# A change to a kernel

A Trainium2 kernel in raw Bass. Each change is traced through the code before it is run; then its result is given, and at the end why.

## The inputs

From the reference program:

~~~python
D_MODEL = 1024
BATCH = 1
SEQ = 512
DEPTH = 2
DEC_BATCH = 8
DEC_SEQ = 8
PAST_LEN = 1024
PAGE_SIZE = 128
N_EVEN = (DEPTH + 1) // 2
N_ODD = DEPTH // 2
ATT_HEADS = 8
HEAD_DIM = 64
ATT_WIDTH = ATT_HEADS * HEAD_DIM
MOBA_BLOCK = 256
MOBA_TOPK = 3
Q_BLOCK = 128
LRU_WIDTH = 512
LRU_BLOCKS = 8
LRU_BLOCK_DIM = LRU_WIDTH // LRU_BLOCKS
LRU_C = 8.0
CONV_W = 4
EVEN_IN = 3 * ATT_WIDTH + 2 * LRU_WIDTH
EVEN_MIX = ATT_WIDTH + LRU_WIDTH
SSD_INNER = 2 * D_MODEL
SSD_HEAD_DIM = 64
SSD_HEADS = SSD_INNER // SSD_HEAD_DIM
SSD_GROUPS = 8
SSD_HPG = SSD_HEADS // SSD_GROUPS
SSD_STATE = 128
SSD_CHUNK = 128
SSD_CONV_DIM = SSD_INNER + 2 * SSD_GROUPS * SSD_STATE
SSD_IN = SSD_INNER + SSD_CONV_DIM + SSD_HEADS
D_FF = 2816
N_EXPERTS = 8
TOP_K = 2
D_FF_EXPERT = 1408
DN_ALPHA = (2 * DEPTH) ** 0.25
DN_BETA = (8 * DEPTH) ** -0.25
LN_EPS = 1e-5
RMS_EPS = 1e-6
kernel_name = 'moba_rglru_ssd_hybrid_step'
F32 = jnp.float32
~~~

The reference program's inputs, by name, type and shape:

~~~text
x_prompt: float32 [1, 512, 1024]
x_sample: float32 [8, 8, 1024]
cache_k: float32 [1, 80, 128, 8, 64]
cache_v: float32 [1, 80, 128, 8, 64]
page_table: int32 [8, 8]
state_lru_h: float32 [1, 8, 512]
state_lru_conv: float32 [1, 8, 3, 512]
state_ssm: float32 [1, 8, 32, 64, 128]
state_ssd_conv: float32 [1, 8, 3, 4096]
w_in_even: float32 [1, 1024, 2560]
lru_conv_w: float32 [1, 4, 512]
lru_conv_b: float32 [1, 512]
lru_w_a: float32 [1, 8, 64, 64]
lru_b_a: float32 [1, 8, 64]
lru_w_x: float32 [1, 8, 64, 64]
lru_b_x: float32 [1, 8, 64]
lru_lambda: float32 [1, 8, 64]
w_out_even: float32 [1, 1024, 1024]
ssd_w_in: float32 [1, 1024, 6176]
ssd_conv_w: float32 [1, 4, 4096]
ssd_conv_b: float32 [1, 4096]
ssd_dt_bias: float32 [1, 32]
ssd_a_log: float32 [1, 32]
ssd_d: float32 [1, 32]
ssd_norm_g: float32 [1, 2048]
ssd_w_out: float32 [1, 2048, 1024]
ffn_w1: float32 [1, 1024, 2816]
ffn_w3: float32 [1, 1024, 2816]
ffn_w2: float32 [1, 2816, 1024]
moe_router: float32 [1, 1024, 8]
moe_w1: float32 [1, 8, 1024, 1408]
moe_w3: float32 [1, 8, 1024, 1408]
moe_w2: float32 [1, 8, 1408, 1024]
ln_mix_g: float32 [2, 1024]
ln_mix_b: float32 [2, 1024]
ln_ffn_g: float32 [2, 1024]
ln_ffn_b: float32 [2, 1024]
~~~

## The kernel

This version passes the check below. Parts that the changes do not touch are left out, as marked.

~~~python
from contextlib import ExitStack
import numpy as np
import concourse.bass as bass
from concourse import mybir
F32 = mybir.dt.float32
F32R = mybir.dt.float32r
I32 = mybir.dt.int32
ALU = mybir.AluOpType
ACT = mybir.ActivationFunctionType
AX = mybir.AxisListType.X
ds = bass.ds
P = 128
D = 1024
KD = D // P
SEQ, DEC_B, DEC_T = 512, 8, 8
NS = DEC_B * DEC_T
T = SEQ + NS
HALF = T // 2
# ... lines 19 to 30 left out
FF = 2816
SG, SH, SN = 8, 32, 128
XT, BC = 2048 // P, 8
XBC = XT + 2 * BC
SCONV = XBC * P
SIN = 2048 + SCONV + SH
NE, FE, FET = 8, 1408, 1408 // P
ALPHA = float(4 ** 0.25)
LN_EPS, RMS_EPS = 1e-5, 1e-6
NEG = -1e30
SLOTS = 4
KMAX = 11
CW = 2 * P
RAW = 3
# ... lines 45 to 51 left out
C_XBC = C_L2 + KD // 2
C_DT = C_XBC + XBC // 2
C_Z = C_DT + 1
C_L6 = C_Z + XT // 2
C_MOE = C_L6 + KD
PER_E = FET + KD // 2
NSLOT = 6
# ... lines 59 to 62 left out
FROUNDS = FF // FE
# ... lines 64 to 67 left out
        self.eng, self.sem, self.n, self.turn = eng, sem, 0, 0
# ... lines 69 to 79 left out
        self.sem, self.at = sem, {n: i + 1 for i, n in enumerate(names)}
    def __getitem__(self, name):
        return self.at[name]
def build(nc, I, O):
    ctx = ExitStack()
    with ctx:
        def sb(name, shape, dt=F32):
            return ctx.enter_context(nc.sbuf_tensor(name, shape, dt))
        def sem(name):
            return ctx.enter_context(nc.semaphore(name))
        ring = sb("ring", [P, SLOTS, KMAX, CW])
        ring_base = nc.sbuf_base - 4 * SLOTS * KMAX * CW
        xT = sb("xT", [P, KD, T])
# ... lines 93 to 100 left out
        ones = sb("ones", [P, P])
# ... lines 102 to 115 left out
        eps = sb("eps", [P, 2])
        pages = sb("pages", [1, DEC_B * NPAGES], I32)
        stat = sb("stat", [P, 160])
        before = sb("before", [P, P])
# ... lines 120 to 127 left out
        ps = ctx.enter_context(nc.psum_tensor("ps", [P, 8, 512], F32))
        def at(off, *dims):
            n = int(np.prod(dims))
            assert off + n <= ARENA, (off, dims, ARENA)
            v = arena[:, off:off + n]
            if len(dims) == 2:
                return v.rearrange("p (a b) -> p a b", a=dims[0])
            if len(dims) == 3:
                return v.rearrange("p (a b c) -> p a b c", a=dims[0], b=dims[1])
            return v
# ... lines 138 to 168 left out
        w_l2 = at(18688, KD, D)
# ... lines 170 to 174 left out
        qa = [spare(t, 2560, DEC_B // 2, 2, 32) for t in range(AT)]
        xf_h, xf_l = split_at("xf_h", 0, KD, T), split_at("xf_l", 4608, KD, T)
# ... lines 177 to 183 stand in the diff
        acc = at(27648 + 4 * PADT, 2, PADT)
        x_raw = [spare(0, 2048 * n, KD, CW) for n in range(2)]
        SLOT = KMAX * CW
        in_dt = split_spare("in_dt", C_DT % SLOTS, 0, KD, CW)
        xw_h = [split_spare("xw_h0", 0, 4096, KD, P), split_spare("xw_h1", 3, 0, KD, P)]
        xw_l = [split_spare("xw_l0", 3, 1024, KD, P), in_dt[:, :, P:CW]]
        assert C_DT % SLOTS == 2 and 4096 + KD * P <= 2 * SLOT
# ... lines 191 to 194 left out
        dec_m = e_flat[0:NS, 0:256].rearrange("p (h t b) -> p h t b", h=2, t=XT)
# ... lines 196 to 226 left out
        def slot_views(n, where, off, base):
            raw = where[:, off:off + 2048]
            lo = nc.alloc_sbuf_tensor_at(f"blk_lo{n}", [P, 2048], F32R, offset=base + 4 * off)
            hi = nc.alloc_sbuf_tensor_at(f"blk_hi{n}", [P, 2048], F32R, offset=base + 4 * (off + 2048))
# ... lines 231 to 265 left out
        ln_g = [par[:, 1, 48:56], par[:, 1, 80:88], par[:, 1, 56:64], par[:, 1, 88:96]]
        ln_b = [par[:, 1, 64:72], par[:, 1, 96:104], par[:, 1, 72:80], par[:, 1, 104:112]]
# ... lines 268 to 271 left out
        loaded = [sem(f"loaded{s}") for s in range(SLOTS)]
        moe_loaded = [sem(f"moe_loaded{s}") for s in range(RAW)]
        used = sem("used")
# ... lines 275 to 281 left out
        stages = ["l1", "l2", "xb", "z", "l6"]
        first = dict(l1=C_L1, l2=C_L2, xb=C_XBC, dt=C_DT, z=C_Z, l6=C_L6)
        per_unit = dict(l6=2)
        def done(stage, n):
            return SLOTS + first[stage] + per_unit.get(stage, 1) * (n + 1)
# ... lines 287 to 294 stand in the diff
        tp_mm, tp_up, out_mm, out_up = [sem(n) for n in ("tp_mm", "tp_up", "out_mm", "out_up")]
        v_in, v_in_last = [sem(f"v_in{n}") for n in range(2)], [sem(f"v_in_last{n}") for n in range(2)]
# ... lines 297 to 313 left out
        w_hi, w_lo, w_used = sem("w_hi"), sem("w_lo"), sem("w_used")
# ... lines 315 to 336 left out
        def z_bank(t):
            return (0, 2, 6)[t % 3]
        def l2_bank(d):
            b = (0, 4, 6, 2)[d % 4]
            return ps[:, b:b + 2, 0:HALF]
# ... lines 342 to 383 left out
        def _(sp):
# ... lines 385 to 491 left out
            sp.wait_ge(ss_out, 16 * XT)
            sp.wait_ge(y_ok, XT)
            w6 = I["ssd_w_out"][0]
            for m in range(1, NZ + KD):
                j, h = (m - NZ) // 2, (m - NZ) % 2
                if m >= 2:
                    sp.wait_ge(w_lo, LO0 + z_last(m - 2) + 1)
                for dst, src in (pair(w, 0, KD, m * CW) if m < NZ else pair(w6, 8 * h, 8, j * CW))(z_raw[m % 2]):
                    sp.dma_start(dst, src).then_inc(loaded[(C_Z + m) % SLOTS], 16)
            def moe_block(r, e, b):
# ... lines 502 to 506 left out
                else:
# ... lines 508 to 510 left out
                    sp.dma_start(raw[:, 0:m * D].rearrange("p (f n) -> p f n", f=m), w[:, f:f + m, :]).then_inc(here, 16)
# ... lines 512 to 517 stand in the diff
            st = sp.dma_start
            st(O["ssd_conv_prompt"][0, 0], tail_s[0:HIST, :]).then_inc(tl_out, 16)
# ... lines 520 to 525 left out
            st(ln_row_g, I["ln_ffn_g"][1:2, :].broadcast_to([P, D])).then_inc(in_par, 16)
            st(ln_row_b, I["ln_ffn_b"][1:2, :].broadcast_to([P, D])).then_inc(in_par, 16)
# ... lines 528 to 557 left out
        def _(pool):
# ... lines 559 to 618 left out
            pool.wait_ge(free["l1"], 8)
# ... lines 620 to 634 left out
            for t_, pn, sn, out in ((k_tok, "k_prompt", "k_sample", k_out), (v_tok, "v_prompt", "v_sample", v_out)):
                pool.wait_ge(kvt_up, 4 if out is k_out else 8)
                pool.wait_ge(kvt_up_a, 4 if out is k_out else 8)
                st(O[pn][0, 0].rearrange("(c p) h d -> p c (h d)", p=P), t_[:, 0:NCH, :]).then_inc(out, 16)
                st(O[sn][0].rearrange("b t h d -> (b t) (h d)"), t_[0:NS, NCH, :]).then_inc(out, 16)
            for s in range(NA):
# ... lines 641 to 643 left out
                for hh in range(2):
                    rc = stat[:, 144 + 2 * (s % 2) + hh:145 + 2 * (s % 2) + hh]
                    pool.tensor_tensor(pp[s % 2][hh][:, 0:w], pp[s % 2][hh][:, 0:w], rc.broadcast_to([P, w]), ALU.mult).then_inc(pn_ok, 1)
                if s + 4 < NA:
# ... lines 648 to 654 stand in the diff
            def by_sequence(g):
                pool.wait_ge(pre_up, 4 * g + PRE_UP["small"])
# ... lines 657 to 702 left out
            pool.wait_ge(ss_out, 16 * XT)
# ... lines 704 to 707 left out
        def _(pe):
            mmul, tr = pe.matmul, pe.transpose
            pe.sem_inc(used, SLOTS)
            def unit(stage, n, bank, parts, X, M=P):
                pe.wait_ge(free[stage], n + 1)
# ... lines 713 to 715 left out
                for s, v, _, _, _ in parts:
                    pe.wait_ge(s, v)
                tiles = 1 if M < P else 2
                for q, (_, _, slot, k0, nk) in enumerate(parts):
                    for j in range(tiles):
                        for k in range(nk):
                            for h in range(2):
                                last = mmul(ps[0:M, bank + 2 * j + h, 0:HALF], slot[:, k, j * P:j * P + M],
                                            X[:, k0 + k, HALF * h:HALF * (h + 1)],
                                            start=(k0 + k == 0), stop=(k0 + k == total - 1))
# ... lines 726 to 748 stand in the diff
                    pe.wait_ge(xt_up, u - 3)
                for q in range(4):
                    if u < 8:
                        last = tr(ps[0:27, 4 + u % 4, q * P:(q + 1) * P], ssd_tail[:, 4 * u + q, :], ident[:])
                    else:
                        last = tr(ps[0:36, 4 + u % 4, q * P:(q + 1) * P], lru_tail[:, q, :], ident[:])
                last.then_inc(xt_mm, 1)
# ... lines 756 to 776 left out
            pe.wait_ge(free["l1"], 2 + L1_GATES)
# ... lines 778 to 909 left out
            for s in range(NA + 5):
# ... lines 911 to 942 left out
                if pr is not None:
# ... lines 944 to 947 left out
                        l2_half(2, range(4, 8), True, False)
            pe.wait_ge(out_up, len(OUTS))
# ... lines 950 to 958 stand in the diff
                if n >= 2:
                    pe.wait_ge(f_bank, n - 1)
# ... lines 961 to 980 stand in the diff
                for c, (m, c0) in enumerate(CHUNKS):
                    for r in ((0,) if m == P else (0, NS)):
                        last = mmul(ps[r:r + m, 7, c * SH:(c + 1) * SH], xT[:, k, c0:c0 + m], ring[:, C_DT % SLOTS, k, 0:SH],
                                    start=False, stop=(k == KD - 1), skip_group_check=True)
            last.then_inc(pe_step.sem, 1)
            def xb_unit(n, j):
                pe.wait_ge(free["xb"], n + 1)
                if j == 1:
                    pe.wait_ge(dve_step.sem, dve_step["dt_a"])
                for q in range(2):
                    pe.wait_ge(w_lo, 2 * RAW + TILES * FROUNDS + 2 * n + q + 1)
                    for part_, (w, a) in enumerate(((xw_h[q], xs_h), (xw_l[q], xs_h), (xw_h[q], xs_l))):
                        for k in range(KD):
                            if j == 0 and q == 0 and part_ == 0:
                                pe.wait_ge(x_lo, KD + k + 1)
# ... lines 996 to 998 left out
                    last.then_inc(w_used if q == 0 else used, 1)
# ... lines 1000 to 1002 left out
            pe.wait_ge(free["xb"], XU - SLOTS + 1)
# ... lines 1004 to 1132 left out
            pe.wait_ge(y_ok, XT)
            pe.wait_ge(ss_ok, 2 * XT)
# ... lines 1135 to 1142 left out
            def z_products(i, bank, first, final, ready):
                for part_, w in enumerate((wz_h, wz_l, wz_h)):
                    if part_ < 2:
                        pe.wait_ge(w_lo if part_ else w_hi, (LO0 if part_ else HI0) + i + 1)
                    for k in range(KD):
                        x = ready(part_ == 2, k)
                        for h in range(2):
                            last = mmul(ps[:, bank + h, 0:HALF], w[i % 3][:, k, :], x[:, HALF * h:HALF * (h + 1)],
                                        start=(first and part_ == 0 and k == 0), stop=(final and part_ == 2 and k == KD - 1))
                last.then_inc(w_used, 1)
            for i in range(XT):
                def ready(low, k):
                    if i == 0:
                        pe.wait_ge(x_lo if low else x_hi, (2 * KD if low else 0) + k + 1)
                    return (xz_l if low else xz_h)[:, k, :]
                if i >= 3:
                    pe.wait_ge(free["z"], i - 2)
                z_products(i, z_bank(i), True, True, ready)
                if i >= 2 and i % 2 == 0:
                    z_sums(i // 2 - 1)
# ... lines 1163 to 1170 stand in the diff
                            pe.wait_ge(yl_ok if low else yh_ok, 4 * h + k // 2 + 1)
                        return (y_l if low else y_h)[:, 8 * h + k, :]
# ... lines 1173 to 1178 stand in the diff
                pe.wait_ge(ln_out, 2 * KD + k + 1)
                for h in range(2):
                    last = mmul(ps[0:NE, h, 0:HALF], router[:, k, :], xT[:, k, HALF * h:HALF * (h + 1)], start=(k == 0), stop=(k == KD - 1))
            last.then_inc(pe_step.sem, 1)
            def token_rows(n):
                m, c0 = CHUNKS[n // 2]
                pe.wait_ge(xt_up, 9 + n - 3 if n >= 4 else 6 + n)
                for k in range(4):
                    last = tr(ps[0:m, 4 + n % 4, k * P:(k + 1) * P], xT[:, 4 * (n % 2) + k, c0:c0 + m], ident[:])
# ... lines 1188 to 1221 left out
            def up_tile(r, f):
                pe.wait_ge(up_free, FET * r + f + 1)
                for j in range(2):
# ... lines 1225 to 1230 left out
                    _, wh, wl = blk[b % NSLOT]
# ... lines 1232 to 1239 left out
            def down_tile(r, f):
# ... lines 1241 to 1244 left out
                _, wh, wl = blk[b % NSLOT]
# ... lines 1246 to 1279 left out
            for c, (m, c0) in enumerate(CHUNKS):
                if c >= 2:
                    pe.wait_ge(end_dve, END_DVE[f"row{c - 2}"])
                for g in range(2):
                    for q, (u, y) in enumerate(((0, yl_h), (0, yl_l), (1, yl_h), (1, yl_l))):
                        if c == 0:
                            s_ = dve_step if y is yl_l else act_step
                            pe.wait_ge(s_.sem, s_[f"y{'l' if y is yl_l else 'h'}{2 * g + u}"])
# ... lines 1288 to 1290 left out
        def _(act):
# ... lines 1292 to 1307 left out
            ld(shist_in[0:DEC_B * HIST, :], I["state_ssd_conv"][0].rearrange("b t d -> (b t) d")).then_inc(in_par, 16)
            def banks(b):
# ... lines 1310 to 1333 stand in the diff
                    f(tail_s[0:27, u * 512:(u + 1) * 512], ps[0:27, 4 + u % 4, :], ACT.Copy).then_inc(xt_up, 1)
                else:
                    f(tail_l[0:36, :], ps[0:36, 4 + u % 4, :], ACT.Copy).then_inc(xt_up, 1)
# ... lines 1337 to 1339 left out
            def l1(n):
                act.wait_ge(used, done("l1", n))
                f(halves(proj[:, 2 * L1_ORDER[n] + 1, :]), banks(L1_BANK[n] + 2), ACT.Copy).then_inc(free_act1, 1)
# ... lines 1343 to 1345 left out
            f(stat[:, 8:12], stat[:, 4:8], ACT.Exp, scale=-1.0).then_inc(act_step.sem, 1)
            act.wait_ge(dve_step.sem, dve_step["lam_u"])
            f(stat[:, 16:20], stat[:, 12:16], ACT.Ln).then_inc(act_step.sem, 1)
            for n in range(4, L1_GATES):
                l1(n)
            for t in range(LT):
                act.wait_ge(gr_mm, t + 1)
                f(halves(lru_a[:, t * T:(t + 1) * T]), banks(2 * t), ACT.Sigmoid, bias=b_gate[0][:, t:t + 1]).then_inc(gr_ok, 1)
            for t in range(LT):
                act.wait_ge(gi_mm, t + 1)
                f(halves(lru_i[:, t * T:(t + 1) * T]), banks(2 * t), ACT.Sigmoid, bias=b_gate[1][:, t:t + 1]).then_inc(gi_ok, 1)
# ... lines 1357 to 1361 left out
            f(lru_t[:], lru_t[:], ACT.Sqrt).then_inc(act_step.sem, 1)
            def tokens(n):
                act.wait_ge(kvt_tr, n + 1)
                dst = (k_tok if n < 4 else v_tok)
                f(dst[0:NS, NCH, (n % 4) * P:(n % 4 + 1) * P], ps[0:NS, TOK_BANK[n] + 1, 0:P], ACT.Copy).then_inc(kvt_up_a, 1)
# ... lines 1367 to 1413 left out
            def heads_out(pr):
                act.wait_ge(out_mm, OUTS["pv_s", pr] + 1)
                f(o_s[:].rearrange("p b n -> p (b n)"), ps[:, 3, 0:2 * P], ACT.Copy).then_inc(out_up, 1)
            for s in range(NA + 5):
# ... lines 1418 to 1436 left out
                if pr is not None:
# ... lines 1438 to 1440 left out
            act.sem_inc(w_used, RAW)
            def f_round(n):
                u, m = n % TILES, n // 2
                K = KD if u // 2 < FET else FET
                if n % 2 == 0:
# ... lines 1446 to 1455 stand in the diff
                        f_round(u)
                if n % PER_E < FET:
                    act.wait_ge(w_used, RAW + 2 * n + 2)
# ... lines 1459 to 1464 stand in the diff
                    act.wait_ge(loaded[c % SLOTS], 32 * (c // SLOTS + 1 + (c % SLOTS == C_DT % SLOTS)))
                    act.wait_ge(w_used, RAW + TILES * FROUNDS + n)
# ... lines 1467 to 1476 stand in the diff
                act.wait_ge(used, done("xb", n))
                act.wait_ge(cv_y, n + 1)
                b, s = 4 * (j % 2), 2 * (j % 2)
                f(raw[:, s:s + 2, HIST:HIST + HALF], ps[:, b:b + 4:2, 0:HALF], ACT.Copy)
                f(raw[:, s:s + 2, HIST + HALF:HIST + SEQ], ps[:, b + 1:b + 4:2, 0:SEQ - HALF], ACT.Copy)
                for q in range(2):
                    smp = raw[:, s + q, HIST + SEQ:].rearrange("p (b t) -> p b t", t=HIST + DEC_T)
                    last = f(smp[:, :, HIST:], ps[:, b + 1 + 2 * q, SEQ - HALF:HALF].rearrange("p (b t) -> p b t", t=DEC_T), ACT.Copy)
                last.then_inc(free["xb"], 1)
# ... lines 1486 to 1558 left out
            def z_round(i):
# ... lines 1560 to 1563 left out
                f(wz_h[i % 3][:], z_raw[m % 2][:, 0:KD, q * P:(q + 1) * P], ACT.Copy).then_inc(w_hi, 1)
            def z_root(n):
# ... lines 1566 to 1568 left out
                f(halves(z_r), banks(4), ACT.Sqrt, bias=eps[:, 1:2], scale=1.0 / (2 * P)).then_inc(z_rt, 1)
            def y_high(n):
                act.wait_ge(z_ok, n + 1)
                f(y_h[:, 2 * n:2 * n + 2, :], xbc[:, 2 * n:2 * n + 2, :], ACT.Copy).then_inc(yh_ok, 1)
            act.wait_ge(y_ok, XT)
            act.wait_ge(ss_ok, 2 * XT)
            z_round(0)
            for k in range(KD):
                f(xz_h[:, k, :], xT[:, k, :], ACT.Copy).then_inc(x_hi, 1)
            z_round(1)
            act.wait_ge(ss_out, 16 * XT)
            z_round(2)
            for i in range(XT):
                act.wait_ge(w_used, USED0 + i + 1)
                if i >= 2:
                    act.wait_ge(z_gate, i - 1)
                f(halves(z_s[:, i % 2, :]), banks(z_bank(i)), ACT.Silu).then_inc(free["z"], 1)
                z_round(i + 3)
                if i % 2:
# ... lines 1588 to 1593 left out
                    f(z_q[:], xbc[:, 2 * n:2 * n + 2, :], ACT.Square).then_inc(z_sqd, 1)
            y_high(NZ - 2)
            z_root(NZ - 1)
# ... lines 1597 to 1603 stand in the diff
                raw, hi, _ = blk[b % NSLOT]
                act.wait_ge(blk_in[b % NSLOT], 16 * (3 * r + b // NSLOT + 1))
                f(hi[:, 0:width(b)], raw[:, 0:width(b)], ACT.Copy).then_inc(blk_hi, 1)
            def sorted_hi(r):
                act.wait_ge(xg_tr, r + 1)
                for s in range(4):
                    f(xgs[:, 2 * s:2 * s + 2, 0, :], ps[:, s, 0:2 * CAP].rearrange("p (k n) -> p k n", k=2), ACT.Copy).then_inc(xs_hi, 1)
            for n in range(10):
                m = CHUNKS[n // 2][0]
                act.wait_ge(xt_mm, 9 + n + 1)
                f(xt[0:m, n // 2, 512 * (n % 2):512 * (n % 2) + 512], ps[0:m, 4 + n % 4, :], ACT.Copy).then_inc(xt_up, 1)
# ... lines 1615 to 1625 left out
            def hidden_hi(r, v):
                act.wait_ge(hm_ok, FET * r + v + 1)
                f(hs[:, 2 * CAP * v:2 * CAP * v + CAP], e_m[:, v % 2, :], ACT.Copy).then_inc(hh_ok, 1)
            def up_round(r):
                for v in range(FET):
                    act.wait_ge(up_mm, 2 * FET * r + 2 * v + 2)
                    act.wait_ge(up_free, FET * r + v + 2)
                    f(e_l[:], ps[:, 2 * (v % 2):2 * (v % 2) + 2, CAP:2 * CAP], ACT.Copy).then_inc(lc_ok, 1)
# ... lines 1634 to 1662 left out
            for g in range(2):
                for u in range(2):
                    f(yl_h[:, u, 512 * g:512 * g + 512], ps[:, 4 + 2 * u + g, :], ACT.Copy).then_inc(act_step.sem, 1)
            sm, nm, vs, sd = [stat[:, 8 * n:8 * n + 5] for n in range(4)]
            def row_sum(c):
                m = CHUNKS[c][0]
                act.wait_ge(end_dve, END_DVE[f"row{c}"])
                f(junk[c % 2][0:m], xt[0:m, c, :], ACT.Identity, accum_out=sm[0:m, c:c + 1]).then_inc(end_act, 1)
            def row_std(c):
                m = CHUNKS[c][0]
                act.wait_ge(end_dve, END_DVE[f"mean{c}"])
                f(junk[2][0:m], xt[0:m, c, :], ACT.Square, bias=nm[0:m, c:c + 1], accum_out=vs[0:m, c:c + 1]).then_inc(end_act, 1)
                act.wait_ge(end_act, END_ACT[f"std{c}"] - 1)
                f(sd[0:m, c:c + 1], vs[0:m, c:c + 1], ACT.Sqrt, bias=eps[0:m, 0:1], scale=1.0 / D).then_inc(end_act, 1)
# ... lines 1677 to 1682 left out
        def _(dve):
            link = Chain(dve, dve_c)
            tt, tsc, stt, cp = dve.tensor_tensor, dve.tensor_scalar, dve.scalar_tensor_tensor, dve.tensor_copy
            def banks(b):
# ... lines 1687 to 1708 stand in the diff
                cp(xT[:, k, 0:SEQ], ps[:, b, :])
                cp(xT[:, k, SEQ:T], ps[:, b + 1, 0:NS]).then_inc(x_up, 1)
# ... lines 1711 to 1720 left out
            dve.sem_inc(free["l1"], 2)
            def l1(n):
                dve.wait_ge(used, done("l1", n))
                cp(halves(proj[:, 2 * L1_ORDER[n], :]), banks(L1_BANK[n])).then_inc(free["l1"], 1)
# ... lines 1725 to 1727 left out
            dve.wait_ge(free["l1"], 4)
# ... lines 1729 to 1843 left out
            def choose(pr):
# ... lines 1845 to 1861 left out
                tsc(stat[:, 40:44], pen, stat[:, 44:45], None, ALU.add).then_inc(s_bias, 1)
            def normalise_s(pr):
# ... lines 1864 to 1866 left out
                tsc(p_s[pr % 2], p_s[pr % 2], stat[:, 138:139], None, ALU.mult).then_inc(s_pn, 1)
            for s in range(NA + 5):
# ... lines 1869 to 1877 left out
                if back_pr(s) is not None:
# ... lines 1879 to 1881 left out
                if pr is not None:
# ... lines 1883 to 1886 left out
                    turned(s - 1)
                if s < NA and s % 4 == 2:
# ... lines 1889 to 1908 stand in the diff
            for n in range(PER_E * FROUNDS):
                r, v = n // PER_E, n % PER_E
                for u in (2 * n + 3, 2 * n + 4):
                    if u < TILES * FROUNDS:
                        f_rest(u)
                if v < FET:
                    dve.wait_ge(f_silu, FET * r + v + 1)
                    if n:
                        dve.wait_ge(f_hid, FET * r + v)
                    tt(halves(f_m[:]), halves(f_s[:]), banks(4 * (n % 2) + 2), ALU.mult).then_inc(f_bank, 1)
# ... lines 1919 to 1939 stand in the diff
            for hh in range(2):
                r = 64 * hh
                cp(d_exp[r:r + 64, :], d_row[r:r + 64, hh:SH:2])
            link(cp(dt_t[0], ps[:, 7, 0:5 * SH]))
            stt(dt_t[1], dt_t[0], -1.0, dt_t[0], ALU.mult, ALU.max).then_inc(dve_step.sem, 1)
            link(dve.memset(raw[:, :, 0:HIST], 0.0))
            dve.sem_inc(cv_y, 2)
            def conv(n, j):
                dve.wait_ge(free["xb"], n + 3)
# ... lines 1949 to 2102 left out
            def y_rest(n):
                dve.wait_ge(yh_ok, n + 1)
                tt(y_l[:, 2 * n:2 * n + 2, :], xbc[:, 2 * n:2 * n + 2, :], y_h[:, 2 * n:2 * n + 2, :].bitcast(F32), ALU.subtract).then_inc(yl_ok, 1)
# ... lines 2106 to 2110 left out
            dve.wait_ge(ss_out, 16 * XT)
            for k in range(KD):
                dve.wait_ge(x_hi, k + 1)
                tt(xz_l[:, k, :], xT[:, k, :], xz_h[:, k, :].bitcast(F32), ALU.subtract).then_inc(x_lo, 1)
            z_rest(1)
            z_rest(2)
            for i in range(XT):
                v = xbc[:, i, :]
                dve.wait_ge(free["z"], i + 1)
# ... lines 2120 to 2129 left out
            y_rest(NZ - 1)
            for t in range(KD):
# ... lines 2132 to 2141 stand in the diff
            def gw(off, *dims):
                v = g_w[:, off:off + int(np.prod(dims))]
# ... lines 2144 to 2147 left out
            cp(halves(logit_rows[0:NE, :]), ps[0:NE, 0:2, 0:HALF]).then_inc(dve_step.sem, 1)
# ... lines 2149 to 2170 left out
            tt(g_w[:, 255:260], best[:, 1], best[:, 0], ALU.subtract).then_inc(dve_step.sem, 1)
# ... lines 2172 to 2204 left out
            def blk_rest(r, b):
                raw, hi, lo = blk[b % NSLOT]
# ... lines 2207 to 2342 left out
    arrays, I, O = {}, {}, {}
# ... lines 2344 to 2346 left out
        I[name] = nc.dram_tensor("in_" + name, a.shape, mybir.dt.from_np(a.dtype), kind="ExternalInput").ap()
# ... lines 2348 to 2352 left out
~~~

## The check

Each version is built for the chip and then run in the instruction-level simulator with its race detector on. The run must end, and the outputs must be finite and agree with the reference within bounds. A version can fail by a data race, a semaphore race, a deadlock, NaN or inf, wrong values, a read of memory that it has not written, or a refusal by the build. The simulator fills memory that was never written with NaN and refuses most reads of bytes that still belong to an earlier tile.

## Change 1, to the kernel above

~~~diff
--- before.py
+++ after.py
@@ -177,7 +177,13 @@
         hid_h, hid_l = split_at("hid_h", 9216, FET, T), split_at("hid_l", 15552, FET, T)
         fw_h, fw_l = split_at("fw_h", 21888, RAW, KMAX, P), split_at("fw_l", 26112, RAW, KMAX, P)
         f_s, f_m = at(30336, T), at(30912, T)
-        ln_mem = [(at(b, KD, T), at(b + 4608, T), at(b + 5184, T)) for b in (15552, 0, 15552, 15552)]
+        ln_sqs = [[at(T * k, T) for k in range(KD)], [at(T * k, T) for k in range(KD)],
+                  [at(22528 + T * k, T) for k in range(6)] + [at(21312 + T * k, T) for k in range(2)]]
+        ln_sum, ln_shift, ln_sqsum, ln_std_t, ln_rstd, ln_mean = [
+            [at(off, T) for off in offs] for offs in (
+                (4608, 4608, 18432), (10368, 6912, 19008), (5184, 5184, 19584),
+                (10944, 7488, 20160), (9216, 5760, 20736), (9792, 6336, 8192))]
+        LN_K, LN_S, LN_Q = (2, 6, 4), (0, 0, 0), (4, 2, 2)
         xbc = at(0, XBC, T)
         xs_h, xs_l = split_at("xs_h", 18432, KD, T), split_at("xs_l", 23040, KD, T)
         raw = at(27648, 4, PADT)
@@ -287,8 +293,14 @@
         free = {s: sem(f"free_{s}") for s in stages}
         free_act1 = sem("free_act1")
         f_bank, f_silu, f_hid, x_lo = sem("f_bank"), sem("f_silu"), sem("f_hid"), sem("x_lo")
-        ln_ready = sem("ln_ready")
-        ln_mu, ln_c, ln_sq, ln_var, ln_std, ln_n, ln_out = [sem(f"ln_{n}") for n in ("mu", "c", "sq", "var", "std", "n", "out")]
+        ln_c, ln_sq, ln_d, ln_n, ln_hi, ln_out = [sem(f"ln_{n}") for n in ("c", "sq", "d", "n", "hi", "out")]
+        ln_dve, ln_pe, ln_act = [sem(f"ln_{n}") for n in ("dve", "pe", "act")]
+        def by_dve(n, what):
+            return 6 * n + ("sum4", "shift", "sum6", "sq6", "mean", "var").index(what) + 1
+        def by_pe(n, what):
+            return 3 * n + ("first", "mean", "sq").index(what) + 1
+        def by_act(n, what):
+            return 2 * n + ("mean2", "std").index(what) + 1
         gr_mm, gr_ok, gi_mm, gi_ok = [sem(n) for n in ("gr_mm", "gr_ok", "gi_mm", "gi_ok")]
         kvt_tr, kvt_up, kvt_up_a, k_out, v_out = [sem(n) for n in ("kvt_tr", "kvt_up", "kvt_up_a", "k_out", "v_out")]
         qz_ok, sc_mm, mx_ok, ex_ok, rc_ok, pn_ok = [sem(n) for n in ("qz_ok", "sc_mm", "mx_ok", "ex_ok", "rc_ok", "pn_ok")]
@@ -512,6 +524,7 @@
             sp.wait_ge(fs_out, 16 * SG)
             sp.wait_ge(ss_out, 16 * XT)
             sp.wait_ge(w_used, USED0 + NZT)
+            sp.wait_ge(ln_dve, by_dve(2, "sq6"))
             for b in range(NSLOT):
                 moe_block(0, 0, b)
             sp.wait_ge(xt_up, 9)
@@ -648,7 +661,7 @@
                     pool.wait_ge(pn_ok, 2 * s + 2)
                     pool.wait_ge(sc_mm, s + 1)
                     q_zeroed(s + 4)
-            pool.wait_ge(ln_ready, 1)
+            pool.wait_ge(used, done("l2", 3))
             link(pool.memset(blank[:], 0.0))
             pool.dma_start(XG.rearrange("(n p) d -> p n d", p=P), blank[:].unsqueeze(1).broadcast_to([P, ROWS // P, D])).then_inc(blank_out, 16)
             pool.dma_start(YG.rearrange("(n p) d -> p n d", p=P), blank[:].unsqueeze(1).broadcast_to([P, ROWS // P, D])).then_inc(blank_out, 16)
@@ -726,23 +739,31 @@
                     last.then_inc(used, 1)
             def part(c, i=0, k0=0, nk=KD):
                 return (loaded[c % SLOTS], 32 * (c // SLOTS + 1 + i), ring[:, c % SLOTS], k0, nk)
+            def column_sums(bank, v, start, stop):
+                for h in range(2):
+                    last = mmul(ps[:, bank + h, 0:HALF], ones[:], v[:, HALF * h:HALF * (h + 1)], start=start, stop=stop)
+                return last
+            def ln_first_mean(n):
+                pe.wait_ge(ln_dve, by_dve(n, "sum4"))
+                column_sums(LN_K[n], ln_sum[n], True, True).then_inc(ln_pe, 1)
             def layer_norm(n):
-                sq = ln_mem[n][0]
-                pe.wait_ge(ln_ready, n + 1)
-                for k in range(KD):
-                    for h in range(2):
-                        last = mmul(ps[:, h, 0:HALF], ones[:], xT[:, k, HALF * h:HALF * (h + 1)], start=(k == 0), stop=(k == KD - 1))
-                last.then_inc(ln_mu, 1)
+                pe.wait_ge(ln_dve, by_dve(n, "sum6"))
+                column_sums(LN_S[n], ln_sum[n], True, False)
+                pe.wait_ge(ln_c, KD * n + 7)
+                column_sums(LN_S[n], xT[:, 6, :], False, False)
+                pe.wait_ge(ln_dve, by_dve(n, "sq6"))
+                column_sums(LN_Q[n], ln_sqsum[n], True, False)
                 if n == 2:
-                    for u in range(4):
+                    for u in range(2):
                         tails(u)
-                for k in range(KD):
+                pe.wait_ge(ln_c, KD * n + 8)
+                column_sums(LN_S[n], xT[:, 7, :], False, True).then_inc(ln_pe, 1)
+                for k in (6, 7):
                     pe.wait_ge(ln_sq, KD * n + k + 1)
-                    for h in range(2):
-                        last = mmul(ps[:, 2 + h, 0:HALF], ones[:], sq[:, k, HALF * h:HALF * (h + 1)], start=(k == 0), stop=(k == KD - 1))
-                last.then_inc(ln_var, 1)
+                    last = column_sums(LN_Q[n], ln_sqs[n][k], False, k == 7)
+                last.then_inc(ln_pe, 1)
                 if n == 2:
-                    for u in range(4, 9):
+                    for u in range(2, 9):
                         tails(u)
             def tails(u):
                 if u >= 4:
@@ -950,9 +971,13 @@
             for d in range(KD):
                 if d >= 4 and d % 2 == 0:
                     pe.wait_ge(free["l2"], d // 2 - 1)
+                if d == 7:
+                    pe.wait_ge(ln_dve, by_dve(0, "shift"))
                 if d >= 3:
                     l2_half(d, range(4, 8), True, False)
                 l2_half(d, range(4), False, True)
+                if d == 4:
+                    ln_first_mean(0)
             layer_norm(0)
             for n in range(PER_E * FROUNDS):
                 r, v = n // PER_E, n % PER_E
@@ -961,20 +986,40 @@
                 if v == FET:
                     pe.wait_ge(f_hid, FET * (r + 1))
                 K, a_h, a_l = (KD, xf_h, xf_l) if v < FET else (FET, hid_h, hid_l)
+                if n == 0:
+                    pe.wait_ge(w_lo, 2 * RAW + 2)
+                    for k in range(KD):
+                        pe.wait_ge(ln_hi, k + 1)
+                        for j in range(2):
+                            for w in (fw_h, fw_l):
+                                for h in range(2):
+                                    mmul(ps[:, 2 * j + h, 0:HALF], w[:, j, k, :], xf_h[:, k, HALF * h:HALF * (h + 1)],
+                                         start=(k == 0 and w is fw_h), stop=False)
+                    for j in range(2):
+                        for k in range(KD):
+                            if j == 0:
+                                pe.wait_ge(x_lo, k + 1)
+                            for h in range(2):
+                                last = mmul(ps[:, 2 * j + h, 0:HALF], fw_h[:, j, k, :], xf_l[:, k, HALF * h:HALF * (h + 1)],
+                                            start=False, stop=(k == KD - 1))
+                        last.then_inc(w_used, 1)
+                    continue
                 for j in range(2):
                     u = 2 * v + j
                     pe.wait_ge(w_lo, 2 * RAW + 1 + u + TILES * r)
+                    if n == PER_E * FROUNDS - 1 and j == 1:
+                        pe.wait_ge(ln_dve, by_dve(1, "shift"))
                     for q, (w, a) in enumerate(((fw_h, a_h), (fw_l, a_h), (fw_h, a_l))):
                         for k in range(K):
-                            if n == 0 and j == 0 and q == 0:
-                                pe.wait_ge(x_lo, k + 1)
                             for h in range(2):
                                 last = mmul(ps[:, 4 * (n % 2) + 2 * j + h, 0:HALF], w[:, u % RAW, k, :], a[:, k, HALF * h:HALF * (h + 1)],
                                             start=(q == 0 and k == 0), stop=(q == 2 and k == K - 1))
                     last.then_inc(w_used, 1)
+                    if n == PER_E * FROUNDS - 2 and j == 0:
+                        ln_first_mean(1)
             layer_norm(1)
             pe.wait_ge(in_small, 64)
-            pe.wait_ge(loaded[C_DT % SLOTS], 32 * (C_XBC // SLOTS + 1))
+            pe.wait_ge(loaded[C_DT % SLOTS], 32 * (C_XBC // SLOTS + 2))
             mmul(ps[:, 7, 0:5 * SH], ones[0:1, :], dt_row[:].rearrange("p c h -> p (c h)"), start=True, stop=False, skip_group_check=True)
             for k in range(KD):
                 pe.wait_ge(ln_out, KD + k + 1)
@@ -1163,8 +1208,10 @@
             for t in range(KD):
                 if t < 3:
                     pe.wait_ge(free["z"], XT + t - 2)
+                elif t < 7:
+                    pe.wait_ge(free["l6"], t - 2)
                 else:
-                    pe.wait_ge(free["l6"], t - 2)
+                    pe.wait_ge(ln_c, 2 * KD + 5)
                 for h in range(2):
                     def ready(low, k):
                         if t == 0 and k % 2 == 0:
@@ -1173,6 +1220,8 @@
                     z_products(XT + 2 * t + h, z_bank(XT + t), h == 0, h == 1, ready)
                     if t == 0 and h == 0:
                         z_sums(NZ - 1)
+                    if t == 4 and h == 0:
+                        ln_first_mean(2)
             layer_norm(2)
             pe.wait_ge(in_small, 64)
             for k in range(KD):
@@ -1310,24 +1359,19 @@
                 return ps[:, b:b + 2, 0:HALF]
             def halves(v):
                 return v.rearrange("p (h n) -> p h n", h=2)
-            def layer_norm(n):
-                sq, std, _ = ln_mem[n]
-                for k in range(KD):
-                    act.wait_ge(ln_c, KD * n + k + 1)
-                    f(sq[:, k, :], xT[:, k, :], ACT.Square).then_inc(ln_sq, 1)
-                if n == 2:
-                    for u in range(4):
-                        tails(u)
-                act.wait_ge(ln_var, n + 1)
-                f(halves(std), banks(2), ACT.Sqrt, bias=eps[:, 0:1], scale=1.0 / D).then_inc(ln_std, 1)
-                if n == 2:
-                    for u in range(4, 9):
-                        tails(u)
-                for k in range(KD):
-                    act.wait_ge(ln_n, KD * n + k + 1)
-                    if n < 2:
-                        f((xf_h, xs_h)[n][:, k, :], xT[:, k, :], ACT.Identity, bias=ln_b[n][:, k:k + 1], scale=ln_g[n][:, k:k + 1])
-                    f(xT[:, k, :], xT[:, k, :], ACT.Identity, bias=ln_b[n][:, k:k + 1], scale=ln_g[n][:, k:k + 1]).then_inc(ln_out, 1)
+            def square(n, k):
+                act.wait_ge(ln_c, KD * n + k + 1)
+                f(ln_sqs[n][k], xT[:, k, :], ACT.Square).then_inc(ln_sq, 1)
+            def mean_squared(n):
+                act.wait_ge(ln_dve, by_dve(n, "mean"))
+                f(ln_shift[n], ln_mean[n], ACT.Square).then_inc(ln_act, 1)
+            def deviation(n):
+                act.wait_ge(ln_dve, by_dve(n, "var"))
+                f(ln_std_t[n], ln_std_t[n], ACT.Sqrt, bias=eps[:, 0:1]).then_inc(ln_act, 1)
+            def warm_sqrt():
+                f(stat[:, 159:160], eps[:, 0:1], ACT.Sqrt)
+            def scaled(n, k, out):
+                return f(out, xT[:, k, :], ACT.Identity, bias=ln_b[n][:, k:k + 1], scale=ln_g[n][:, k:k + 1])
             def tails(u):
                 act.wait_ge(xt_mm, u + 1)
                 if u < 8:
@@ -1446,10 +1490,22 @@
                     act.wait_ge(moe_loaded[m % RAW], 32 * (m // RAW + 1))
                 act.wait_ge(w_used, n + 1)
                 f(fw_h[:, n % RAW, 0:K, :], ring[:, m % RAW, 0:K, (n % 2) * P:(n % 2 + 1) * P], ACT.Copy).then_inc(w_hi, 1)
+            for k in range(6):
+                square(0, k)
+            warm_sqrt()
             act.wait_ge(used, done("l2", 3))
-            for n in range(RAW):
-                f_round(n)
-            layer_norm(0)
+            f_round(0)
+            square(0, 6)
+            square(0, 7)
+            f_round(1)
+            mean_squared(0)
+            deviation(0)
+            f_round(2)
+            for k in range(KD):
+                act.wait_ge(ln_n, k + 1)
+                scaled(0, k, xf_h[:, k, :]).then_inc(ln_hi, 1)
+            for k in range(KD):
+                scaled(0, k, xT[:, k, :]).then_inc(ln_out, 1)
             for n in range(PER_E * FROUNDS):
                 for u in (2 * n + 3, 2 * n + 4):
                     if u < TILES * FROUNDS:
@@ -1459,6 +1515,12 @@
                     if n:
                         act.wait_ge(f_bank, n)
                     f(halves(f_s[:]), banks(4 * (n % 2)), ACT.Silu).then_inc(f_silu, 1)
+                if n == PER_E * FROUNDS - 2:
+                    for k in range(4):
+                        square(1, k)
+            for k in (4, 5):
+                square(1, k)
+            warm_sqrt()
             def x_round(n, q):
                 if q == 0:
                     c = C_XBC + n
@@ -1467,10 +1529,19 @@
                 else:
                     act.wait_ge(used, SLOTS + C_XBC + n)
                 f(xw_h[q][:], x_raw[n % 2][:, :, q * P:(q + 1) * P], ACT.Copy).then_inc(w_hi, 1)
+            square(1, 6)
+            square(1, 7)
             act.wait_ge(blank_out, 32)
             x_round(0, 0)
+            mean_squared(1)
+            deviation(1)
             x_round(0, 1)
-            layer_norm(1)
+            for k in range(KD):
+                act.wait_ge(ln_n, KD + k + 1)
+                scaled(1, k, xT[:, k, :]).then_inc(ln_out, 1)
+            for k in range(KD):
+                act.wait_ge(ln_out, KD + k + 1)
+                f(xs_h[:, k, :], xT[:, k, :], ACT.Copy).then_inc(ln_hi, 1)
             act.sem_inc(free["xb"], 2)
             act.sem_inc(cv_s, 1)
             def raw_out(n, j):
@@ -1597,7 +1668,24 @@
             y_high(NZ - 1)
             for i in range(XT + 3, NZT):
                 z_round(i)
-            layer_norm(2)
+                if i == XT + 12:
+                    for k in range(4):
+                        square(2, k)
+            for k in (4, 5):
+                square(2, k)
+            warm_sqrt()
+            square(2, 6)
+            square(2, 7)
+            for u in range(2):
+                tails(u)
+            mean_squared(2)
+            tails(2)
+            deviation(2)
+            for u in range(3, 9):
+                tails(u)
+            for k in range(KD):
+                act.wait_ge(ln_n, 2 * KD + k + 1)
+                scaled(2, k, xT[:, k, :]).then_inc(ln_out, 1)
             def width(b):
                 return 1024 if b in (UPB - 2, UPB - 1, BLOCKS - 1) else 2048
             def blk_round(r, b):
@@ -1687,22 +1775,48 @@
                 return ps[:, b:b + 2, 0:HALF]
             def halves(v):
                 return v.rearrange("p (h n) -> p h n", h=2)
-            def layer_norm(n):
-                _, std, rstd = ln_mem[n]
-                dve.wait_ge(ln_mu, n + 1)
-                mu = banks(0)
-                link(tsc(halves(std), mu, 1.0 / D, None, ALU.mult))
+            def ln_add(n, k):
+                if k == 1:
+                    return tt(ln_sum[n], xT[:, 0, :], xT[:, 1, :], ALU.add)
+                return tt(ln_sum[n], ln_sum[n], xT[:, k, :], ALU.add)
+            def ln_shifts(n, alpha):
+                dve.wait_ge(ln_pe, by_pe(n, "first"))
+                tsc(halves(ln_shift[n]), banks(LN_K[n]), 1.0 / (4 * P), None, ALU.mult).then_inc(ln_dve, 1)
+                dve.wait_ge(ln_dve, by_dve(n, "shift"))
+                for k in range(4, KD):
+                    y = xT[:, k, :]
+                    i = stt(y, y, ALPHA, ln_shift[n], ALU.mult, ALU.subtract) if alpha else tt(y, y, ln_shift[n], ALU.subtract)
+                link(i)
+                for k in range(4):
+                    tt(xT[:, k, :], xT[:, k, :], ln_shift[n], ALU.subtract).then_inc(ln_c, 1)
+            def ln_tile(n, k, bank):
+                tt(halves(xT[:, k, :]), halves(xT[:, k, :]), banks(bank), ALU.add).then_inc(ln_c, 1)
+            def ln_partial(n):
+                dve.wait_ge(ln_c, KD * n + 6)
+                tt(ln_sum[n], xT[:, 4, :], xT[:, 5, :], ALU.add).then_inc(ln_dve, 1)
+                for k in range(1, 6):
+                    dve.wait_ge(ln_sq, KD * n + k + 1)
+                    i = tt(ln_sqsum[n], ln_sqs[n][0] if k == 1 else ln_sqsum[n], ln_sqs[n][k], ALU.add)
+                    if k < 5:
+                        link(i)
+                i.then_inc(ln_dve, 1)
+            def layer_norm(n, while_root):
+                y = [xT[:, k, :] for k in range(KD)]
+                dve.wait_ge(ln_pe, by_pe(n, "mean"))
+                tsc(halves(ln_mean[n]), banks(LN_S[n]), 1.0 / D, None, ALU.mult).then_inc(ln_dve, 1)
+                dve.wait_ge(ln_dve, by_dve(n, "mean"))
+                tt(y[0], y[0], ln_mean[n], ALU.subtract).then_inc(ln_d, 1)
+                dve.wait_ge(ln_pe, by_pe(n, "sq"))
+                dve.wait_ge(ln_act, by_act(n, "mean2"))
+                stt(halves(ln_std_t[n]), banks(LN_Q[n]), 1.0 / D, halves(ln_shift[n]), ALU.mult, ALU.subtract).then_inc(ln_dve, 1)
+                while_root()
+                dve.wait_ge(ln_act, by_act(n, "std"))
+                link(dve.reciprocal(ln_rstd[n], ln_std_t[n]))
                 for k in range(KD):
-                    tt(xT[:, k, :], xT[:, k, :], std[:], ALU.subtract).then_inc(ln_c, 1)
-                dve.wait_ge(ln_std, n + 1)
-                link(dve.reciprocal(rstd[:], std[:]))
-                for k in range(KD):
-                    tt(xT[:, k, :], xT[:, k, :], rstd[:], ALU.mult).then_inc(ln_n, 1)
-            def residual(stage, n, bank, last=None):
-                dve.wait_ge(used, done(stage, n))
-                for q in range(2):
-                    i = stt(halves(xT[:, 2 * n + q, :]), halves(xT[:, 2 * n + q, :]), ALPHA, banks(bank + 2 * q), ALU.mult, ALU.add)
-                i.then_inc(last or free[stage], 1)
+                    if k + 1 < KD:
+                        tt(y[k + 1], y[k + 1], ln_mean[n], ALU.subtract).then_inc(ln_d, 1)
+                    dve.wait_ge(ln_d, KD * n + k + 1)
+                    tt(y[k], y[k], ln_rstd[n], ALU.mult).then_inc(ln_n, 1)
             for k in range(KD):
                 dve.wait_ge(x_tr, k + 1)
                 b = 2 * (k % 4)
@@ -1889,20 +2003,33 @@
                     block_stats(s // 4, 0)
                 if s >= 4 and s % 4 == 0 and s <= NA:
                     choose(s // 4 - 1)
-            for j in range(KD // 2):
-                dve.wait_ge(used, done("l2", j))
-                for d in (2 * j, 2 * j + 1):
-                    i = stt(halves(xT[:, d, :]), halves(xT[:, d, :]), ALPHA, l2_bank(d), ALU.mult, ALU.add)
-                i.then_inc(ln_ready if j == 3 else free["l2"], 1)
             def f_rest(n):
                 u, m = n % TILES, n // 2
                 K = KD if u // 2 < FET else FET
                 dve.wait_ge(w_hi, n + 1)
                 tt(fw_l[:, n % RAW, 0:K, :], ring[:, m % RAW, 0:K, (n % 2) * P:(n % 2 + 1) * P], fw_h[:, n % RAW, 0:K, :].bitcast(F32),
                    ALU.subtract).then_inc(w_lo, 1)
-            for n in range(RAW):
-                f_rest(n)
-            layer_norm(0)
+            for j in range(KD // 2):
+                dve.wait_ge(used, done("l2", j))
+                if j < 2:
+                    for d in (2 * j, 2 * j + 1):
+                        i = stt(halves(xT[:, d, :]), halves(xT[:, d, :]), ALPHA, l2_bank(d), ALU.mult, ALU.add)
+                    i.then_inc(free["l2"], 1)
+                    dve.wait_ge(free["l2"], j + 1)
+                    if j == 0:
+                        link(ln_add(0, 1))
+                    else:
+                        link(ln_add(0, 2))
+                        ln_add(0, 3).then_inc(ln_dve, 1)
+                        ln_shifts(0, True)
+                else:
+                    for d in (2 * j, 2 * j + 1):
+                        ln_tile(0, d, (0, 4, 6, 2)[d % 4])
+                    if j == 2:
+                        ln_partial(0)
+            f_rest(0)
+            layer_norm(0, lambda: f_rest(1))
+            f_rest(2)
             for k in range(KD):
                 dve.wait_ge(ln_out, k + 1)
                 tt(xf_l[:, k, :], xT[:, k, :], xf_h[:, k, :].bitcast(F32), ALU.subtract).then_inc(x_lo, 1)
@@ -1919,21 +2046,35 @@
                     dve.wait_ge(f_bank, n + 1)
                     link(cp(hid_h[:, v, :], f_m[:]))
                     tt(hid_l[:, v, :], f_m[:], hid_h[:, v, :].bitcast(F32), ALU.subtract).then_inc(f_hid, 1)
-                else:
+                elif r == 0 or v < FET + 2:
                     dve.wait_ge(w_used, RAW + 2 * n + 2)
                     for q in range(2):
                         y = halves(xT[:, 2 * (v - FET) + q, :])
                         p = banks(4 * (n % 2) + 2 * q)
                         i = stt(y, y, ALPHA, p, ALU.mult, ALU.add) if r == 0 else tt(y, y, p, ALU.add)
-                    i.then_inc(ln_ready if n == PER_E * FROUNDS - 1 else f_bank, 1)
+                    i.then_inc(f_bank, 1)
+                    if r:
+                        dve.wait_ge(f_bank, n + 1)
+                        if v == FET:
+                            link(ln_add(1, 1))
+                        else:
+                            link(ln_add(1, 2))
+                            ln_add(1, 3).then_inc(ln_dve, 1)
+                else:
+                    if v == FET + 2:
+                        ln_shifts(1, False)
+                    dve.wait_ge(w_used, RAW + 2 * n + 2)
+                    for q in range(2):
+                        ln_tile(1, 2 * (v - FET) + q, 4 * (n % 2) + 2 * q)
+                    if v == FET + 2:
+                        ln_partial(1)
             def x_rest(n, q):
                 dve.wait_ge(w_hi, TILES * FROUNDS + 2 * n + q + 1)
                 tt(xw_l[q][:], x_raw[n % 2][:, :, q * P:(q + 1) * P], xw_h[q][:].bitcast(F32), ALU.subtract).then_inc(w_lo, 1)
-            x_rest(0, 0)
+            layer_norm(1, lambda: x_rest(0, 0))
             x_rest(0, 1)
-            layer_norm(1)
             for k in range(KD):
-                dve.wait_ge(ln_out, KD + k + 1)
+                dve.wait_ge(ln_hi, KD + k + 1)
                 tt(xs_l[:, k, :], xT[:, k, :], xs_h[:, k, :].bitcast(F32), ALU.subtract).then_inc(x_lo, 1)
             dve.wait_ge(pe_step.sem, pe_step["dt_mm"])
             dve.wait_ge(in_small, 64)
@@ -2132,10 +2273,23 @@
                 for i in (XT + 2 * t + 3, XT + 2 * t + 4):
                     if i < NZT:
                         z_rest(i)
+                    if i == XT + 11:
+                        ln_shifts(2, True)
                 dve.wait_ge(w_used, USED0 + XT + 2 * t + 2)
-                y = halves(xT[:, t, :])
-                stt(y, y, ALPHA, banks(z_bank(XT + t)), ALU.mult, ALU.add).then_inc(ln_ready if t == KD - 1 else free["l6"], 1)
-            layer_norm(2)
+                if t < 4:
+                    y = halves(xT[:, t, :])
+                    stt(y, y, ALPHA, banks(z_bank(XT + t)), ALU.mult, ALU.add).then_inc(free["l6"], 1)
+                    if t:
+                        dve.wait_ge(free["l6"], t + 1)
+                        if t < 3:
+                            link(ln_add(2, t))
+                        else:
+                            ln_add(2, t).then_inc(ln_dve, 1)
+                else:
+                    ln_tile(2, t, z_bank(XT + t))
+                    if t == 5:
+                        ln_partial(2)
+            layer_norm(2, lambda: None)
             dve.wait_ge(ln_out, 3 * KD)
             lg = stat[:, 40:80]
             l3 = lg.rearrange("p (c e) -> p c e", c=5)
~~~

### Trace

1. The hunks in diff order.
- Memory: `ln_mem` becomes six T=576-wide buffers per norm plus `ln_sqs`, with PSUM banks LN_K=(2,6,4), LN_S=(0,0,0), LN_Q=(4,2,2).
- Semaphores: `ln_ready`, `ln_mu`, `ln_var`, `ln_std` go. `ln_d`, `ln_hi`, `ln_dve`, `ln_pe`, `ln_act` come, with numbering helpers.
- SP waits for `by_dve(2,"sq6")` before the MoE blocks. Pool waits on `used` instead of `ln_ready`.
- PE: `column_sums`, `ln_first_mean`, new `layer_norm`, waits in the l2, FFN and l6 loops, a reordered FFN n=0, and a dt wait of +2.
- ACT: squares moved into the loops, `warm_sqrt`, `scaled`, xs_h copied after xT.
- DVE: shift by the mean of four tiles, partial sums, interleaved normalisation.

2. Algebra. The shift s is the mean of y over tiles 0..3 (`1.0 / (4 * P)`). Do tiles 4..7 get the same shift? Norms 0 and 2 do `ALPHA*x - s`, then `ln_tile` adds the product. Norm 1 has ALPHA applied in r=0 and only subtracts s. The S sum uses tiles 4+5, 6 and 7. Tiles 0..3 sum to zero after the shift, up to rounding, so S/D is the mean. Q holds squares 0..5, 6 and 7, and variance is Q/D − mean², where `mean_squared` overwrites the spent shift. eps enters as the sqrt bias. The cancellation is mild, because c is already near zero mean. Correct.

3. Counters for n=0. `ln_dve`: ln_add(0,3) 1, shift 2, sum6 3, sq6 4, mean 5, var 6, matching the tuple. `ln_pe`: first 1, tile 7 column sum 2, last square 3. `ln_act`: mean2 1, std 2. `ln_c`: four in `ln_shifts`, four in `ln_tile`, 8 in all. `ln_d` and `ln_n` give 8 each. `ln_hi`: 8 in norm 0 and 8 in norm 1, so `KD + k + 1` is right. Each has one incrementing engine, so no foreign increment can meet a wait.

4. The l2 loop. Banks for d=0..7 are 0,4,6,2,0,4,6,2. `free["l2"]` now ends at 2; PE asks for 1 at d=4 and 2 at d=6, so it is enough for the printed waits. `ln_first_mean(0)` follows d=4 and writes banks 2,3. Is d=3 still being read there? sum4 follows the j=1 residual wait, so no. d=7 reuses bank 2 and waits for "shift", which follows DVE's read. S in bank 0 waits for sum6, after tiles 4 and 5 were read from banks 0 and 4, which also frees Q in bank 4. DVE still reads banks 6 and 2 then. No conflict.

5. Cycle in norm 0? ACT squares 0..5 need ln_c up to 6, which needs only l2 j=2. DVE `ln_partial` needs ln_sq 6. ACT then does f_round(0), squares 6 and 7, f_round(1), mean_squared, deviation. DVE does f_rest(0) (w_hi 1), mean, var, f_rest(1) (w_hi 2, produced before mean_squared), reciprocal. f_round(2) precedes ACT's ln_n waits and needs w_used 3, present from the initial RAW increment. No cycle.

6. DVE writes y[0] after only "mean". Has ACT finished square 0? `ln_partial` already waited for ln_sq 2 and above. y[1] onwards follow ln_pe "sq", behind ln_sq 8. PE's raw reads of xT[6] and xT[7] end with ln_pe "mean". Same-engine reads after writes are guarded: ln_d before the multiply, a link before the shifted tiles are used, and a link at each square sum.

7. Norm 0 memory. Squares 0..4608, sum 4608, sqsum 5184, rstd 9216, mean 9792, shift 10368, std 10944..11520: disjoint. xf_h[k] overwrites squares only after ln_n, when DVE (squares 0..5) and PE (6 and 7) have consumed them. xf_l overwrites sum and sqsum later still. hid_h comes after the norm. What attention keeps at 0..5760 and 10368 while l2 runs lies in omitted lines; no verdict can rest on it.

8. FFN n=0. PE waits w_lo 2·RAW+2, the regular value for u=1, so both weight tiles exist. Each bank starts once, at k=0 with fw_h, and stops at the xf_l product with k=7. All three products are present. xf_h is covered by ln_hi and xf_l by x_lo. w_used rises twice, as before. Banks 0..3 hold the old mean and d=7, both read before ln_hi 1.

9. Last FFN trips, PER_E·FROUNDS=30. n=26 and 27 increment f_bank to 27 and 28; PE at n=29 asks for 28. Losing the n=28 increment harms no printed wait. The first mean follows tile 56 and writes banks 6,7; sum4 proves n=27's banks were read. n=29 j=1 reuses bank 6 after "shift". DVE at n=28 does f_rest(59) first: ACT needs w_used 60, which is 3+57, met once tile 56 completes. PE does not wait on DVE for tile 56 beyond weights supplied earlier. No cycle. S in bank 0 and Q in bank 2 are n=28's banks, read before sum6, while DVE reads 4..7.

10. Norm 1 memory. Squares lie in xf_h's place and the rest at 4608..8064 in xf_l's. The first write, ln_sum at n=26, follows w_used for n=26, hence all up tiles; down tiles read hid only. Closed. x_rest(0,0) waits for w_hi 61, issued before mean_squared(1). xs_h is copied after ln_out, and xs_l waits ln_hi. The dt wait of +2 includes the load that x_round(0,0) already waits for ahead of norm 1's scaling, so it cannot block.

11. Norm 2 banks. t=0..7 use 2,6,0,2,6,0,2,6. t=4,5,6 wait for l6 counts 2,3,4, freeing t=1,2,3. t=7 reuses bank 6 after ln_c 21, which is tile 4. Q is bank 2, also t=6's: PE starts it only after ln_c 23, once DVE has read tile 6. S in bank 0 follows sum6. Tails 0 and 1 use banks 4,5, whose shift sum was read; tail 2 in bank 6 follows ln_c 24.

12. Norm 2 order. DVE's ln_shifts follows z_rest(27), which needs z_round(27) and tile 24; ln_first_mean(2) follows tile 24 and needs t=3's sum4. z_round(28) needs tile 25, whose weights were split at t=3. ACT then squares on ln_c 20, produced by that same ln_shifts. No cycle.

13. Norm 2 memory. 18432..21312 holds five buffers, squares 6 and 7 take 21312..22464, the others 22528..25984, mean 8192: internally disjoint. SP's wait for sq6 closes MoE loads against squares 0..5. The block offsets and z-stage buffers are omitted, as are any other users of stat column 159.

14. Operands. `ln_std_t` reads one PSUM tensor and one SBUF tensor. The Trainium skill's PSUM page allows VectorE at most one PSUM tensor input; `ln_tile` and the shift keep to it. Starts stay at partition 0 and each output at 288 columns per bank.

15. Weighing. Every printed wait, bank and count closes. The riskiest new access is PE starting Q in bank 2 right after tile 6, closed by `pe.wait_ge(ln_c, KD * n + 7)`. The remaining risk is arena overlap in omitted lines, where no fault is shown. The forecast is that the version will pass.

Verdict before the run: it passes the check (chance of passing: 82 in 100).

### Result

The version passed the check. It also gave the right result on a Trainium2 chip.

## Why change 1 passed

A near version failed with a semaphore race:

~~~text
SemaphoreRace: PE (I-8326) waits for semaphore $102 loaded2 >= 128, which can be met by SP (I-2058) (incremented it to 112), SP (I-2059) (incremented it to 128) and also by SP (I-2078) (incremented it to 144), SP (I-2083) (incremented it to 160): on hardware the wait may pass after either.
~~~

From that version to this one:

~~~diff
--- before.py
+++ after.py
@@ -1020,5 +1020,5 @@
             layer_norm(1)
             pe.wait_ge(in_small, 64)
-            pe.wait_ge(loaded[C_DT % SLOTS], 32 * (C_XBC // SLOTS + 1))
+            pe.wait_ge(loaded[C_DT % SLOTS], 32 * (C_XBC // SLOTS + 2))
             mmul(ps[:, 7, 0:5 * SH], ones[0:1, :], dt_row[:].rearrange("p c h -> p (c h)"), start=True, stop=False, skip_group_check=True)
             for k in range(KD):
~~~

The easiest place to break is PE's wait before the dt matmuls. From the message, 32 * (C_XBC // SLOTS + 1) is 128, so C_XBC // SLOTS is 3. The assert puts C_DT on slot 2, the slot of `loaded2`. SP raises that semaphore by two pairs of 16, to 112 and 128, then to 144 and 160. The near version waited for 128. With both pairs in flight, any of the four increments can help meet it, so it does not prove the earlier pair landed. The DMA page of the Trainium skill gives the same warning for two DMAs that share a semaphore. The new line waits for 160, the value that the semaphore reaches only after all four.

The kernel before the change also waited for 128. There ACT ran `x_round(0, 0)`, whose `act.wait_ge(loaded[c % SLOTS], ...)` is 32 * (3 + 1 + 1) = 160, before the squares of `layer_norm(1)`. PE waited for those squares through `ln_sq`, so 160 was already reached. Change 1 puts `square(1, 6)` and `square(1, 7)` ahead of `x_round(0, 0)`, and PE's norm no longer passes through that wait. The later `ln_out` wait would, but it comes after the dt wait. No deadlock follows: ACT needs the same 160 before it scales.

The trace in hindsight. The forecast was right. Step 10 came nearest: it matched the dt wait of +2 to the load that `x_round(0,0)` waits for and showed it cannot block. It did not say why 128 had become unsafe, namely that the squares now precede `x_round(0, 0)`. Step 3 checked only the norm semaphores for races, never `loaded`. Step 9 says that PE waits on DVE for tile 56 only for weights, but at n=28 PE also waits for `f_bank` 27. DVE gives that on its n=26 trip, so there is still no cycle. Steps 7 and 13 left overlap with attention data, MoE block offsets and stat column 159 to omitted lines; the pass, also on a chip, shows no harm from them in these runs.

To carry over. When work is moved ahead of another engine's DMA wait, list every later wait that relied on that order, and check that a wait on a semaphore shared by DMAs in flight asks for the sum of all that may have been issued, save those whose increments are ordered after the ones that the wait counts.
